# A change to a kernel

A Trainium2 kernel in raw Bass. Each change is traced through the code before it is run; then its result is given, and at the end why.

## The inputs

From the reference program:

~~~python
D_MODEL = 1024
BATCH = 1
SEQ = 128
DEPTH = 1
DEC_BATCH = 1
DEC_SEQ = 1024
PAST_LEN = 128
GRID_W = 64
HEAD_DIM = 64
ATTN_WIDTH = D_MODEL // 2
N_HEADS = ATTN_WIDTH // HEAD_DIM
N_KV_HEADS = max(N_HEADS // 4, 1)
Q_PER_KV = N_HEADS // N_KV_HEADS
KV_WIDTH = N_KV_HEADS * HEAD_DIM
CONV_WIDTH = D_MODEL - ATTN_WIDTH
CONV_K = 3
WINDOW = 128
BLOCK = 128
ROPE_BASE = 10000.0
AXIS_DIM = HEAD_DIM // 2
N_FREQ = AXIS_DIM // 2
N_GROUPS = 4
EXPERTS_PER_GROUP = 8
N_EXPERTS = N_GROUPS * EXPERTS_PER_GROUP
TOP_K = 2
D_EXPERT = D_MODEL // 4
IN_WIDTH = ATTN_WIDTH + 2 * KV_WIDTH + 3 * CONV_WIDTH
EPS = 1e-6
NEG = -1e30
SCALE = HEAD_DIM ** -0.5
kernel_name = "hybrid_swa_shortconv_hmoe_diffusion_step"
_drawn_inputs = setup_inputs
def setup_inputs(seed: int = 0) -> dict:
    key = jax.random.key(seed)
    ks = jax.random.split(key, 32)
    f32 = jnp.float32
    def nrm(k, shape, scale):
        return jax.random.normal(k, shape, f32) * scale
    L, D = DEPTH, D_MODEL
    return {
        "x_prompt": nrm(ks[0], (BATCH, SEQ, D), 1.0),
        "x_sample": nrm(ks[1], (DEC_BATCH, DEC_SEQ, D), 1.0),
        "cache_k": nrm(ks[2], (DEC_BATCH, DEPTH, PAST_LEN, N_KV_HEADS, HEAD_DIM), 1.0),
        "cache_v": nrm(ks[3], (DEC_BATCH, DEPTH, PAST_LEN, N_KV_HEADS, HEAD_DIM), 1.0),
        "c": nrm(ks[4], (DEC_BATCH, D), 1.0),
        "c_ctx": nrm(ks[5], (D,), 1.0),
        "w_mod": nrm(ks[6], (L, D, 6 * D), 0.5 * D ** -0.5),
        "b_mod": nrm(ks[7], (L, 6 * D), 0.02),
        "norm1_g": 1.0 + nrm(ks[8], (L, D), 0.02),
        "w_in": nrm(ks[9], (L, D, IN_WIDTH), D ** -0.5),
        "conv_w": nrm(ks[10], (L, CONV_K, CONV_WIDTH), CONV_K ** -0.5),
        "conv_b": nrm(ks[11], (L, CONV_WIDTH), 0.02),
        "sink": nrm(ks[12], (L, N_HEADS), 0.5),
        "attn_out_g": 1.0 + nrm(ks[13], (L, ATTN_WIDTH), 0.02),
        "conv_out_g": 1.0 + nrm(ks[14], (L, CONV_WIDTH), 0.02),
        "w_o": nrm(ks[15], (L, ATTN_WIDTH + CONV_WIDTH, D), (ATTN_WIDTH + CONV_WIDTH) ** -0.5),
        "norm2_g": 1.0 + nrm(ks[16], (L, D), 0.02),
        "w_coarse": nrm(ks[17], (L, D, N_GROUPS), D ** -0.5),
        "b_coarse": nrm(ks[18], (L, N_GROUPS), 0.01),
        "w_fine": nrm(ks[19], (L, D, N_EXPERTS), D ** -0.5),
        "b_fine": nrm(ks[20], (L, N_EXPERTS), 0.01),
        "w_gate": nrm(ks[21], (L, N_EXPERTS, D, D_EXPERT), D ** -0.5),
        "w_up": nrm(ks[22], (L, N_EXPERTS, D, D_EXPERT), D ** -0.5),
        "w_down": nrm(ks[23], (L, N_EXPERTS, D_EXPERT, D), D_EXPERT ** -0.5),
        "final_g": 1.0 + nrm(ks[24], (D,), 0.02),
    }
def setup_inputs(seed=0):
    import zlib
    import numpy as np
    out = dict(_drawn_inputs(seed))
    spreads = {}
    factors = {'norm1_g': 3.063,
     'conv_b': 8.0,
     'sink': 64.0,
     'attn_out_g': 8.0,
     'conv_out_g': 5.815,
     'norm2_g': 3.738,
     'b_coarse': 6.193,
     'b_fine': 8.0,
     'final_g': 8.106,
     'cache_k': 8.0,
     'cache_v': 8.0}
    for name, (base, spread) in spreads.items():
        noise = np.random.default_rng([zlib.crc32(name.encode()), seed]).standard_normal(out[name].shape)
        drawn = base * np.exp(spread * noise) if base else spread * noise
        out[name] = __import__('jax').numpy.asarray(drawn.astype(out[name].dtype))
    for name, factor in factors.items():
        out[name] = (out[name] * factor).astype(out[name].dtype)
    return out
~~~

## The kernel

This version passes the check below. Parts that the changes do not touch are left out, as marked.

~~~python
import concourse.bass as bass
from concourse import mybir
from contextlib import ExitStack
import numpy as np
P = 128
D = 1024
KD = D // P
N_LAT, N_CTX = 1024, 128
T = N_LAT + N_CTX
NT = T // P
NB = N_LAT // P
HD = 64
KV = 2
QG = 4
H = KV * QG
CG = 4
GROUPS, PER_GROUP = 4, 8
NE = GROUPS * PER_GROUP
TOPK = 2
FE = 256
# ... lines 21 to 30 left out
def build(nc, a):
# ... lines 32 to 35 left out
    ds = bass.ds
    root = ExitStack()
    def allocator(stack, side="left"):
        def sb(name, shape, dt=F32):
            return stack.enter_context(nc.sbuf_tensor(name, shape, dt, side=side))
        return sb
    def sem(name):
        return root.enter_context(nc.semaphore(name))
    class Chain:
        def __init__(self, eng, name):
            self.eng, self.sem, self.count = eng, sem(name), 0
        def link(self, ins):
            ins.then_inc(self.sem, 1)
            self.count = self.count + 1
            self.eng.wait_ge(self.sem, self.count)
# ... lines 51 to 54 left out
    def raw(ap):
        return ap.bitcast(F32)
# ... lines 57 to 61 left out
    with root:
        sb = allocator(root)
        PS = root.enter_context(nc.psum_tensor("PS", [P, 8, 512], F32))
# ... lines 65 to 69 left out
        before = sb("before", [P, P])
# ... lines 71 to 79 left out
        stack24 = ExitStack()
        sb24 = allocator(stack24)
        cat = sb24("cat", [P, KD, T])
        HALF, FC = KD // 2 * 2 * FE, FE // P
        def expert_weights(stack, suffix=""):
            return (allocator(stack)("gu_lo" + suffix, [P, 3, 2, HALF], F32R),
# ... lines 86 to 91 stand in the diff
            w_gu = allocator(same)("w_gu", [P, 3, 2, HALF])
        with ExitStack() as same:
            sb3 = allocator(same)
            wo_hi = sb3("wo_hi", [P, KD, D], F32R)
# ... lines 96 to 108 left out
            total = sb3("total", [P, 2, H])
# ... lines 110 to 118 left out
        folded = sb12("folded", [P, 2, 32])
# ... lines 120 to 134 left out
        s_folding = sem("s_folding")
# ... lines 136 to 174 left out
        s_masked = sem("s_masked")
        s_exp = sem("s_exp")
# ... lines 177 to 183 left out
        s_wog = sem("s_wog")
        s_wohi = sem("s_wohi")
# ... lines 186 to 196 left out
        with ExitStack() as st:
# ... lines 198 to 253 left out
            NBLK = NT
            NSTEP = NBLK * QG
# ... lines 256 to 334 left out
            def att_gpsimd(pool):
                for n in range(2):
                    pool.wait_ge(s_wi[n], 16)
                    pool.tensor_scalar(w_hi[n][:], w_raw[n][:], 1.0, 1.0, ALU.mult,
                                       ALU.mult).then_inc(s_whi, 1)
# ... lines 340 to 350 left out
                for c in range(2):
                    pool.dma_start(folded[:, c, :], mod_parts[c, :].rearrange("(q n) -> q n", n=32)
# ... lines 353 to 355 left out
                pool.wait_ge(s_foldin, 48)
                gain = norm2_fold[64:96, :].unsqueeze(1).to_broadcast([32, 2, 32])
                pool.tensor_tensor(gained[64:96, :, :], folded[64:96, :, :], gain,
                                   ALU.mult).then_inc(s_folding, 1)
# ... lines 360 to 368 stand in the diff
                    pool.dma_start(mod_g2[0, c * D:(c + 1) * D].rearrange("(q n) -> q n", n=32),
                                   folded[96:P, c, :]).then_inc(s_modrows, 16)
                pool.wait_ge(s_modrows, 64)
                def gain_rows(c):
                    pool.wait_ge(s_wo[c % 2], 16 * (c // 2 + 1))
                    pool.wait_ge(s_wohi, c + 1)
                    pool.tensor_scalar(wo_raw[c % 2][:], wo_raw[c % 2][:], out_g[:, c:c + 1], 1.0,
                                       ALU.mult, ALU.mult).then_inc(s_wog, 1)
                def low_rows(c, half):
                    cols = slice(half * 512, half * 512 + 512)
                    pool.wait_ge(s_wog, c + 1)
                    pool.tensor_tensor(wo_lo[:, c, cols], wo_raw[c % 2][:, cols], raw(wo_hi[:, c, cols]),
                                       ALU.subtract).then_inc(s_wolo, 1)
# ... lines 382 to 396 left out
            def att_scalar(act):
# ... lines 398 to 401 left out
                def square(t):
# ... lines 403 to 409 left out
                    act.activation(ssq[b][:, 1:2], ssq[b][:, 0:1], ACT.Sqrt, bias=eps_col[:],
                                   scale=1.0 / D).then_inc(s_std, 1)
                def high(n):
                    act.wait_ge(s_wi[n % 2], 16 * (n // 2 + 1))
                    act.wait_ge(s_proj, n - 1)
                    act.activation(w_hi[n % 2][:], w_raw[n % 2][:], ACT.Copy).then_inc(s_whi, 1)
# ... lines 416 to 420 left out
                def h_head(k):
                    act.activation(h_hi[:, k, 0:HEAD], cat[:, k, 0:HEAD], ACT.Copy,
                                   scale=s1[:, 0, k:k + 1]).then_inc(s_hhi, 1)
                def h_tail(k):
                    for c, tok in TAILS:
                        act.activation(h_hi[:, k, tok], cat[:, k, tok], ACT.Copy,
                                       scale=s1[:, c, k:k + 1]).then_inc(s_hhb, 1)
                def shift_high(half):
                    act.wait_ge(s_mcol, half + 3)
                    act.activation(h_hi[:, 4 * half:4 * half + 4, T:T + 2],
                                   PS[:, 6 + half, 0:8].rearrange("p (k c) -> p k c", c=2),
                                   ACT.Copy).then_inc(s_shifthi, 1)
# ... lines 433 to 465 left out
                def evict(s, out):
                    b = taken_a[0] % 2
                    act.activation(bias_a[:, b, :], shift_of(s), ACT.Copy).then_inc(s_abias, 1)
# ... lines 469 to 478 left out
                for n in range(2, NCONV):
# ... lines 480 to 487 left out
                    if n % 3 == 2:
                        act.wait_ge(s_taken, 2 * g + 1)
                        act.activation(y_sb[:], u_sb[:], ACT.Identity, bias=conv_b[:, g:g + 1],
                                       scale=conv_w[:, 3 * g + 1:3 * g + 2]).then_inc(s_y0, 1)
# ... lines 492 to 528 left out
                def wo_high(c):
                    act.wait_ge(s_wo[c % 2], 16 * (c // 2 + 1))
                    act.activation(wo_hi[:, c, :], wo_raw[c % 2][:], ACT.Copy,
                                   scale=out_g[:, c:c + 1]).then_inc(s_wohi, 1)
# ... lines 533 to 548 left out
            def att_vector(dve):
# ... lines 550 to 722 left out
                def rope_half(h):
                    cols = slice(h * 512, h * 512 + 512)
# ... lines 725 to 816 left out
            def att_tensor(pe):
                def turn(t):
# ... lines 819 to 823 left out
                    cols = xn[t % 2][:].rearrange("p (q k) -> p k q", k=KD)
# ... lines 825 to 971 left out
                def score(m):
                    b, g = m // QG, m % QG
                    if m >= 2:
                        pe.wait_ge(s_masked, 2 * m - 2)
# ... lines 976 to 1082 left out
        s_zero = sem("s_zero")
# ... lines 1084 to 1086 left out
        s_wd = [sem(f"s_wd{i}") for i in range(3)]
        stack45 = ExitStack()
        sb45 = allocator(stack45, "right")
        slotf = sb45("slotf", [P, TOPK, NT])
        entry = sb45("entry", [P, TOPK, NT, 2, NE])
        tab = sb45("tab", [P, NE], I32)
# ... lines 1093 to 1098 stand in the diff
            sb4 = allocator(st, "right")
            with ExitStack() as same:
                allocator(same, "right")("below_xrows", [P, 3 * D])
                xrows = allocator(same, "right")("xrows", [P, 3, D])
            with ExitStack() as same:
                allocator(same, "right")("below_gu_hi", [P, 6 * D])
                gu_hi0 = allocator(same, "right")("gu_hi0", [P, 2, HALF], F32R)
# ... lines 1106 to 1133 left out
            tot = sb4("tot", [P, NE])
# ... lines 1135 to 1149 left out
            def mix_sync(sp):
# ... lines 1151 to 1153 left out
                def load_d(n):
                    sp.dma_start(w_d[:, n % 3, :], a["w_down"][n]).then_inc(s_wd[n % 3], 16)
# ... lines 1156 to 1195 left out
            def mix_gpsimd(pool):
                def fold_squares(t):
                    pool.wait_ge(s_csq, t + 1)
                    four = csq[:].rearrange("p (g c) n -> p g c n", g=2)
                    pool.tensor_tensor(four[:, :, 0:2, :], four[:, :, 0:2, :],
                                       four[:, :, 2:4, :], ALU.add).then_inc(s_folded, 1)
                    pool.wait_ge(s_folded, 2 * t + 1)
                    pool.tensor_tensor(four[:, :, 0, :], four[:, :, 0, :],
                                       four[:, :, 1, :], ALU.add).then_inc(s_folded, 1)
# ... lines 1205 to 1220 left out
            def mix_scalar(act):
                def prepare(t):
                    act.wait_ge(s_o, t + 1)
                    act.activation(csq[:], tile(cat, t), ACT.Square).then_inc(s_csq, 1)
                    if t > 1:
                        prepare_high(t)
                def prepare_high(t):
                    act.activation(cat_hi[t % 2][:], tile(cat, t), ACT.Copy).then_inc(s_chi, 1)
                def group_std(t):
# ... lines 1230 to 1232 left out
                    act.activation(gstd[:], PS[:, 6 if t else 7, 0:2 * P:P], ACT.Sqrt, bias=eps_col[:],
                                   scale=2.0 / D).then_inc(s_gstd, 1)
# ... lines 1235 to 1250 left out
                def root(bias, scale_of, t):
                    act.activation(xss[:, 1:2], scale_of, ACT.Sqrt, bias=bias,
                                   scale=1.0 / D).then_inc(s_xstd, 1)
                def body(t):
# ... lines 1255 to 1261 left out
                    act.activation(halves(att[:]), ATT_BANKS, ACT.Copy,
                                   scale=grs[:, 0:1]).then_inc(s_att, 1)
# ... lines 1264 to 1275 left out
                def last_att(i):
# ... lines 1277 to 1279 left out
                    act.activation(att[:, HALF_COLS[i]], PS[:, i, :], ACT.Copy,
                                   scale=grs[:, 0:1]).then_inc(s_att, 1)
# ... lines 1282 to 1314 left out
            def mix_vector(dve):
                chain.eng = dve
                link = chain.link
# ... lines 1318 to 1384 left out
                def choose(b):
# ... lines 1386 to 1391 left out
                    dve.tensor_tensor(ce[:, tiles, :], coarse, spread(cmax[:, tiles], GROUPS),
                                      ALU.subtract).then_inc(s_rdve, 1)
# ... lines 1394 to 1405 left out
                    dve.tensor_tensor(both[:, tiles, :], oh[:, 0, tiles, :], oh[:, 1, tiles, :],
                                      ALU.add).then_inc(s_both, 1)
# ... lines 1408 to 1452 left out
                def add_table(b):
# ... lines 1454 to 1457 left out
                    else:
                        dve.wait_ge(s_tabread, b)
                        dve.tensor_tensor(tabacc[:], PS[:, 7, TABLE:TABLE + 2 * NE], tabacc[:],
                                          ALU.add).then_inc(s_tabread, 1)
# ... lines 1462 to 1474 left out
                def low_weights(h):
                    dve.wait_ge(s_hi, h + 1)
                    dve.tensor_tensor(gu_lo[:, 0, h, :], w_gu[:, 0, h, :], raw(gu_hi0[:, h, :]),
                                      ALU.subtract).then_inc(s_lo, 1)
# ... lines 1479 to 1489 left out
                dve.tensor_scalar(xss[:, 4:5], xss[:, 0:1], 1.0 / D, float(EPS),
                                  ALU.mult, ALU.add).then_inc(s_bias, 1)
# ... lines 1492 to 1504 left out
                link(dve.tensor_tensor(tot[:], PS[:, 1, 0:NE], tabacc[:, 0:NE], ALU.add))
                dve.tensor_scalar(no_slot[:], tot[:], 0.0, float(BIG), ALU.is_equal, ALU.mult
                                  ).then_inc(s_empty, 1)
                dve.wait_ge(s_empty, 1)
                dve.scalar_tensor_tensor(tab[:], tot[:], -1.0, no_slot[:], ALU.add, ALU.add
# ... lines 1510 to 1512 left out
                                  ).then_inc(s_tab, 1)
                weigh(6, 3, 3)
                low_weights(0)
# ... lines 1516 to 1521 stand in the diff
                dve.wait_ge(s_gatesum, 1)
                dve.tensor_tensor(gtab[:], PS[:, 2, 0:NE], tabacc[:, NE:2 * NE], ALU.add
                                  ).then_inc(s_tab, 1)
                low_weights(1)
            def main_group(pe, t, n, g):
# ... lines 1527 to 1533 left out
                if t == 0:
                    pe.wait_ge(s_masked, 2 * NT * QG - 2 + 2 * g)
# ... lines 1536 to 1554 left out
            def mix_tensor(pe):
# ... lines 1556 to 1652 left out
                placed(PS[:, 1, 0:NE], 3, slice(0, 1), first=False).then_inc(s_tabps, 1)
                pe.wait_ge(s_gate, 4)
                placed(PS[:, 2, 0:NE], 2, slice(1, 2), final=False)
                placed(PS[:, 2, 0:NE], 3, slice(1, 2), first=False).then_inc(s_gatesum, 1)
# ... lines 1657 to 1659 left out
        s_g2row = sem("s_g2row")
# ... lines 1661 to 1665 left out
        s_xhi = sem("s_xhi")
        s_xlo = sem("s_xlo")
        s_gu = sem("s_gu")
        s_silu = sem("s_silu")
# ... lines 1670 to 1675 stand in the diff
        s_shift = sem("s_shift")
        s_odone = sem("s_odone")
        s_oid = sem("s_oid")
# ... lines 1679 to 1685 stand in the diff
        s_heldhot, heldhot_base = s_hlb, 2 * KD
        s_yhi, yhi_base = s_hhi, KD
        s_ylo, ylo_base = s_s1, 4
        s_blend = sem("s_blend")
        s_x3, x3_base = s_tap, 4 * CG
# ... lines 1691 to 1695 left out
        LAP = (NE + 2) // 3
        HELD = NE - 1
        ORDER = [4, 5, 0, 1, 8, 6, 2, 3, 7]
        DVE_SUM = ORDER[1]
# ... lines 1700 to 1705 stand in the diff
            with ExitStack() as same:
                match = allocator(same, "right")("match", [P, TOPK, NT, P])
            sb6("xrows_again", [P, 3, D])
            sb6("gu_hi0_again", [P, 2, HALF], F32R)
            gu_hi = [gu_hi0, sb6("gu_hi1", [P, 2, HALF], F32R)]
            xT_hi = sb6("xT_hi", [P, 2, KD, P], F32R)
            xT_lo = sb6("xT_lo", [P, 2, KD, P], F32R)
            silu_g = sb6("silu_g", [P, FE])
            act_a = sb6("act_a", [P, FE])
# ... lines 1715 to 1720 stand in the diff
            fss = sb6("fss", [P, NT, 3])
            held_id = sb6("held_id", [P, 1])
            held_hi, held_lo = gu_hi[1][:, 0, 0:D], gu_hi[1][:, 1, 0:D]
            def held_rows(t):
# ... lines 1725 to 1741 left out
            with nc.Block() as block:
                @block.sync
                def _(sp):
# ... lines 1745 to 1750 left out
                    def load_d(n):
                        sp.dma_start(w_d[:, n % 3, :], a["w_down"][n]).then_inc(s_wd[n % 3], 16)
                    sp.wait_ge(s_gx[0], 16)
                    sp.dma_start(g2row[:].rearrange("p c n -> p (c n)"),
                                 mod_g2.to_broadcast([P, 2 * D])).then_inc(s_g2row, 16)
# ... lines 1756 to 1759 left out
                    for n in range(NE):
# ... lines 1761 to 1764 left out
                        if 1 <= n and n + 2 < NE:
                            sp.wait_ge(s_down, n)
                            load_d(n + 2)
                    def one_round(r):
                        def one_expert(e, m):
# ... lines 1770 to 1773 left out
                            sp.dma_start(w_d[:, 0, :],
                                         a["w_down"][ds(e, 1)].rearrange("a p n -> (a p) n")
                                         ).then_inc(s_wd[0], 16)
# ... lines 1777 to 1780 left out
                    sp.wait_ge(s_zero, 16)
                    for b in range(2):
                        sp.wait_ge(s_out[b], 16 * (NE // 2 - b))
                    for t in ORDER:
                        if t < 6:
                            sp.wait_ge(s_gu, 2 * (NE - [2, 1, 3][t // 2] + 1))
                        else:
                            sp.wait_ge(s_down, NE - [2, 1, 3][t - 6] + 1)
                        sp.dma_start(yt[:, t, :, :].rearrange("p k n -> p (k n)"),
                                     y_rows[2 * t * P:2 * (t + 1) * P, :].rearrange(
                                         "(p k) n -> p (k n)", k=TOPK)).then_inc(s_yt[t], 16)
# ... lines 1792 to 1797 left out
                def _(pool):
# ... lines 1799 to 1801 left out
                    pool.memset(yrows[:, 1, :], 0.0).then_inc(s_yclear, 1)
                    pool.wait_ge(s_yclear, yclear_base + 1)
                    pool.indirect_dma_start(
# ... lines 1805 to 1807 left out
                        oob_is_err=False).then_inc(s_zero, 16)
# ... lines 1809 to 1815 left out
                    def scatter(n):
                        pool.wait_ge(s_y, n + 1)
                        pool.indirect_dma_start(
# ... lines 1819 to 1821 left out
                            oob_is_err=False).then_inc(s_out[n % 2], 16)
# ... lines 1823 to 1828 left out
                    for b in range(2):
                        pool.wait_ge(s_out[b], 16 * (NE // 2 - b))
                    pool.sem_inc(s_odone, 1)
                    def one_round(r):
                        pool.wait_ge(s_tab, 4 * r + 8)
                        pool.sem_inc(s_pass, 1)
                        def one_expert(e, m):
                            pool.tensor_copy(oid[:, 0:1], tabg[:, ds(e, 1)]).then_inc(s_oid, 1)
                            pool.tensor_copy(oid[:, 1:2], tab[:, ds(e, 1)]).then_inc(s_oid, 1)
# ... lines 1838 to 1845 left out
                            pool.indirect_dma_start(
# ... lines 1847 to 1849 left out
                                oob_is_err=False).then_inc(s_out[0], 16)
                            pool.wait_ge(s_out[0], 16 * NE // 2 + 16 * m + 16)
# ... lines 1852 to 1854 left out
                    for t in POOL_SUMS:
                        pool.wait_ge(s_yt[t], yt_base + 16)
                        pool.tensor_tensor(yt[:, t, 0, :], yt[:, t, 0, :], yt[:, t, 1, :],
                                           ALU.add).then_inc(s_psum, 1)
                @block.scalar
                def _(act):
# ... lines 1861 to 1869 left out
                    def xhigh(n):
# ... lines 1871 to 1873 left out
                        act.activation(banked(xT_hi[:, n % 2, :, :]), PS[:, 3:5, :], ACT.Copy
                                       ).then_inc(s_xhi, 1)
                    def silu(n):
                        act.wait_ge(s_gu, 2 * n + 2)
                        if n >= 1:
                            act.wait_ge(s_a, n)
                        act.activation(silu_g[:], PS[:, n % 2, 0:FE], ACT.Silu).then_inc(s_silu, 1)
                    def turned(n):
# ... lines 1882 to 1890 stand in the diff
                    act.wait_ge(s_turnx, 1)
                    act.activation(xT_hi[:, 0, 4:8, :].rearrange("p k n -> p (k n)"), PS[:, 4, :],
                                   ACT.Copy).then_inc(s_xhi, 1)
# ... lines 1894 to 1912 stand in the diff
                        def one_expert(e, m):
                            act.wait_ge(s_wgu[0][0], 16 * LAP + 16 * m + 16)
                            act.activation(gu_hi[0][:], w_gu[:, 0, :, :], ACT.Copy
                                           ).then_inc(s_hi, 1)
                            act.wait_ge(s_turnx, NE + m + 1)
                            act.activation(banked(xT_hi[:, 0, :, :]), PS[:, 3:5, :], ACT.Copy
                                           ).then_inc(s_xhi, 1)
                            act.wait_ge(s_gu, 2 * NE + m + 1)
                            act.activation(silu_g[:], PS[:, 0, 0:FE], ACT.Silu).then_inc(s_silu, 1)
                            act.wait_ge(s_turna, NE + m + 1)
                            act.activation(aT[:, 0, :, :], PS[:, 2, 0:FE].rearrange(
                                "p (c n) -> p c n", c=FC), ACT.Copy).then_inc(s_aT, 1)
# ... lines 1925 to 1929 left out
                    act.wait_ge(s_out[0], 16 * NE // 2)
                    act.wait_ge(s_ylo, ylo_base + 1)
                    for i, t in enumerate(ORDER):
                        act.wait_ge(s_x3, x3_base + i + 1)
# ... lines 1934 to 1936 left out
                        act.activation(fss[:, t, 1:2], fss[:, t, 0:1], ACT.Sqrt, bias=eps_col[:],
                                       scale=1.0 / D).then_inc(s_fstd, 1)
                @block.vector
                def _(dve):
# ... lines 1941 to 1944 left out
                    link = chain.link
                    def low(n, h):
                        dve.wait_ge(s_hi, 2 * n + h + 1)
                        dve.tensor_tensor(gu_lo[:, n % 3, h, :], w_gu[:, n % 3, h, :],
                                          raw(gu_hi[n % 2][:, h, :]), ALU.subtract
                                          ).then_inc(s_lo, 1)
                    def xlow(n):
                        dve.wait_ge(s_xhi, n + 1)
                        dve.tensor_tensor(banked(xT_lo[:, n % 2, :, :]), PS[:, 3:5, :],
                                          banked(raw(xT_hi[:, n % 2, :, :])),
                                          ALU.subtract).then_inc(s_xlo, 1)
                    def product(n):
                        dve.wait_ge(s_silu, n + 1)
                        if n >= 1:
                            dve.wait_ge(s_turna, n)
# ... lines 1960 to 1973 stand in the diff
                        dve.tensor_tensor(halves(yrows[:, n % 2, :]), PS[:, 5:7, :],
                                          halves(yrows[:, n % 2, :]), ALU.mult).then_inc(s_y, 1)
                    def place(k):
                        return dve.tensor_tensor(
                            match[:, k, :, :], tiles(slot_id[:]), spread(slotf[:, k, :], P),
                            ALU.is_equal).then_inc(s_match, 1)
                    def read_table(done):
                        dve.wait_ge(s_tabps, done + 2)
                        dve.tensor_scalar(empty[:], PS[:, 7, 0:NE], 0.0, float(BIG), ALU.is_equal,
                                          ALU.mult).then_inc(s_empty, 1)
                        dve.wait_ge(s_empty, done)
                        dve.scalar_tensor_tensor(tab[:], PS[:, 7, 0:NE], -1.0, empty[:], ALU.add,
                                                 ALU.add).then_inc(s_tab, 1)
                        dve.wait_ge(s_tab, 4 * done - 3)
# ... lines 1988 to 1993 stand in the diff
                    dve.tensor_tensor(xT_lo[:, 0, 0:4, :].rearrange("p k n -> p (k n)"), PS[:, 3, :],
                                      raw(xT_hi[:, 0, 0:4, :]).rearrange("p k n -> p (k n)"),
                                      ALU.subtract).then_inc(s_frontlo, 1)
                    dve.wait_ge(s_xhi, 1)
                    dve.tensor_tensor(xT_lo[:, 0, 4:8, :].rearrange("p k n -> p (k n)"), PS[:, 4, :],
                                      raw(xT_hi[:, 0, 4:8, :]).rearrange("p k n -> p (k n)"),
                                      ALU.subtract).then_inc(s_xlo, 1)
                    low(1, 0)
                    xlow(1)
                    dve.wait_ge(s_g2row, 16)
# ... lines 2004 to 2025 stand in the diff
                        dve.scalar_tensor_tensor(
                            held_rows(t), slot_id[:], float(t * P),
                            held_id[:].to_broadcast([P, P]), ALU.add, ALU.is_equal
                            ).then_inc(s_heldhot, 1)
                    out(NE - 1)
                    dve.wait_ge(s_yhi, yhi_base + 1)
                    dve.tensor_tensor(held_lo, yrows[:, HELD % 2, :], raw(held_hi),
                                      ALU.subtract).then_inc(s_ylo, 1)
                    def one_round(r):
                        dve.wait_ge(s_odone, NE * r + 1)
                        dve.tensor_scalar(slotf[:], slotf[:], float(P), None, ALU.subtract
# ... lines 2037 to 2041 left out
                        def one_expert(e, m):
                            dve.wait_ge(s_odone, m + 1)
                            dve.tensor_copy(ogate[:], gtab[:, ds(e, 1)]).then_inc(s_ogate, 1)
                            dve.wait_ge(s_hi, 2 * NE + m + 1)
                            dve.tensor_tensor(gu_lo[:, 0, :, :], w_gu[:, 0, :, :],
                                              raw(gu_hi[0][:]), ALU.subtract
                                              ).then_inc(s_lo, 1)
                            dve.wait_ge(s_xhi, NE + m + 1)
                            dve.tensor_tensor(banked(xT_lo[:, 0, :, :]), PS[:, 3:5, :],
                                              banked(raw(xT_hi[:, 0, :, :])), ALU.subtract
                                              ).then_inc(s_xlo, 1)
                            dve.wait_ge(s_silu, NE + m + 1)
                            dve.wait_ge(s_ogate, 2 * m + 1)
# ... lines 2055 to 2066 stand in the diff
                                              halves(yrows[:, 0, :]), ALU.mult).then_inc(s_y, 1)
                        dve.wait_ge(s_tab, 4 * r + 8)
                        dve.sem_inc(s_pass, 1)
                        each_expert(dve, r, one_expert)
                    overflow(dve, one_round)
# ... lines 2072 to 2080 stand in the diff
                        dve.wait_ge(s_fr, fr_base + i + 1)
                        dve.scalar_tensor_tensor(yt[:, t, 0, :], yt[:, t, 0, :], fss[:, t, 2:3],
                                                 fg[:], ALU.mult, ALU.mult).then_inc(s_fin, 1)
                    dve.wait_ge(s_p7, p7_base + 16)
                    dve.wait_ge(s_yt[DVE_SUM], yt_base + 16)
                    dve.tensor_tensor(yt[:, DVE_SUM, 0, :], yt[:, DVE_SUM, 0, :],
                                      yt[:, DVE_SUM, 1, :], ALU.add).then_inc(s_dsum, 1)
# ... lines 2088 to 2093 left out
                def _(pe):
# ... lines 2095 to 2097 left out
                    def turn_x(n):
# ... lines 2099 to 2101 left out
                        cols = xrows[:, n % 3, :].rearrange("p (q k) -> p k q", k=KD)
# ... lines 2103 to 2108 left out
                    def products(o, hi, lo, x, h):
                        for k in range(4):
                            cols = slice(k * 2 * FE, (k + 1) * 2 * FE)
# ... lines 2112 to 2127 left out
                    def turn_a(n):
# ... lines 2129 to 2131 left out
                        cols = act_a[:].rearrange("p (q c) -> p c q", c=FC)
                        for c in range(FC):
                            o = n % 2 * FE + c * P
                            last = pe.transpose(PS[:, 2, o:o + P], cols[:, c, :], ident[:])
                        last.then_inc(s_turna, 1)
                    def down(n):
                        pe.wait_ge(s_aT, n + 1)
                        pe.wait_ge(s_wd[n % 3], 16 * (n // 3 + 1))
# ... lines 2140 to 2149 stand in the diff
                            for t in range(NT):
                                last = pe.matmul(
                                    PS[:, 7, 0:2 * NE], match[:, k, t, :],
                                    entry[:, k, t, :, :].rearrange("p a e -> p (a e)"),
                                    start=k == 0 and t == 0, stop=k == TOPK - 1 and t == NT - 1)
                        last.then_inc(s_tabps, 1)
                    turn_x(0)
                    for n in range(NE):
                        if n == HELD:
# ... lines 2159 to 2173 left out
                    def one_round(r):
                        pe.wait_ge(s_match, 2 * r + PLACED + 2)
                        table()
                        def one_expert(e, m):
                            pe.wait_ge(s_gx[0], 16 * LAP + 16 * m + 16)
                            cols = xrows[:, 0, :].rearrange("p (q k) -> p k q", k=KD)
# ... lines 2180 to 2196 left out
                            pe.wait_ge(s_wd[0], 16 * LAP + 16 * m + 16)
                            for half in range(2):
                                for c in range(FC):
                                    cols = slice(c * D + half * 512, c * D + half * 512 + 512)
# ... lines 2201 to 2203 left out
                            last.then_inc(s_down, 1)
# ... lines 2205 to 2208 left out
                    def from_rows(i, t, first):
                        if t in POOL_SUMS:
                            pe.wait_ge(s_psum, psum_base + POOL_SUMS.index(t) + 1)
# ... lines 2212 to 2223 left out
                    def from_held(i, t, first):
                        pe.wait_ge(s_heldhot, heldhot_base + t + 1)
                        pe.wait_ge(s_ylo, ylo_base + 1)
                        for half in range(2):
                            cols = slice(half * 512, half * 512 + 512)
# ... lines 2229 to 2236 left out
                    for i, t in enumerate(ORDER):
                        if i >= 4:
                            pe.wait_ge(s_x3, x3_base + i - 3)
# ... lines 2240 to 2247 left out
def kernel(**inputs):
# ... lines 2249 to 2251 left out
    def cols(v, n=P):
# ... lines 2253 to 2285 left out
    free, before, after = np.zeros((P, P)), np.where(m >= q, 0, NEG), np.where(m <= q, 0, NEG)
# ... lines 2287 to 2327 left out
~~~

## The check

Each version is built for the chip and then run in the instruction-level simulator with its race detector on. The run must end, and the outputs must be finite and agree with the reference within bounds. A version can fail by a data race, a semaphore race, a deadlock, NaN or inf, wrong values, a read of memory that it has not written, or a refusal by the build. The simulator fills memory that was never written with NaN and refuses most reads of bytes that still belong to an earlier tile.

## Change 1, to the kernel above

~~~diff
--- before.py
+++ after.py
@@ -86,6 +86,10 @@
                     allocator(stack)("w_d" + suffix, [P, 3, FC * D]))
         with ExitStack() as same:
             gu_lo, w_d = expert_weights(same)
+        with ExitStack() as same:
+            sbw = allocator(same)
+            sbw("below_wd_lo", [P, 3, 2, HALF])
+            wd_lo = sbw("wd_lo", [P, 3, FC * D], F32R)
         with ExitStack() as same:
             yt = allocator(same)("yt", [P, NT, TOPK, D])
         with ExitStack() as same:
@@ -360,9 +364,7 @@
                 pool.wait_ge(s_folding, 1)
                 pool.tensor_tensor(folded[64:96, :, :], gained[64:96, :, :], gain,
                                    ALU.add).then_inc(s_folding, 1)
-                pool.tensor_tensor(folded[96:P, 1, :], folded[96:P, 1, :], folded[96:P, 0, :],
-                                   ALU.subtract).then_inc(s_folding, 1)
-                pool.wait_ge(s_folding, 3)
+                pool.wait_ge(s_folding, 2)
                 for c in range(2):
                     pool.dma_start(mod_rows[c, :].rearrange("(q n) -> q n", n=32),
                                    folded[0:96, c, :]).then_inc(s_modrows, 16)
@@ -1093,6 +1095,7 @@
         tabg = sb45("tabg", [P, NE], I32)
         gtab = sb45("gtab", [P, NE])
         of_ctx = sb45("of_ctx", [P, NE])
+        no_ctx = sb45("no_ctx", [P, NE])
         tabacc = sb45("tabacc", [P, 2 * NE])
         count = sb45("count", [P, 1], I32)
         with ExitStack() as st:
@@ -1516,6 +1519,7 @@
                 counted(6, 3, PS[:, 0, 3 * NE:6 * NE])
                 link(dve.tensor_reduce(countf[:], run[:, NT, :], AX, ALU.max))
                 dve.tensor_copy(count[:], countf[:]).then_inc(s_count, 1)
+                dve.tensor_scalar(no_ctx[:], tot[:], float(TOPK * N_LAT), None, ALU.is_le)
                 dve.tensor_scalar(of_ctx[:], tot[:], float(TOPK * N_LAT), None, ALU.is_gt
                                   ).then_inc(s_tab, 1)
                 dve.wait_ge(s_count, 1)
@@ -1670,6 +1674,10 @@
         s_a = sem("s_a")
         s_turna = sem("s_turna")
         s_aT = sem("s_aT")
+        s_aThi, aThi_base = s_wohi, KD
+        s_aTlo, aTlo_base = s_wog, KD
+        s_dhi, dhi_base = s_exp, 2 * NSTEP
+        s_dlo, dlo_base = s_masked, 2 * NSTEP
         s_down = sem("s_down")
         s_y = sem("s_y")
         s_out = [sem(f"s_out{i}") for i in range(2)]
@@ -1679,7 +1687,7 @@
         s_ogate = sem("s_ogate")
         s_yt, yt_base = [*s_xload, s_mod_bias, s_cvec, s_ident, *s_rows], 16
         s_sum, sum_base = s_proj, IN_CHUNKS
-        s_psum, psum_base = s_folding, 3
+        s_psum, psum_base = s_folding, 2
         s_yclear, yclear_base = s_modclear, 1
         s_dsum, dsum_base = s_modp, 4
         s_heldid, heldid_base = s_hlo, KD
@@ -1700,6 +1708,9 @@
         POOL_SUMS = ORDER[2:7]
         with ExitStack() as st:
             expert_weights(st, "_held")
+            wd_hi = allocator(st)("wd_hi", [P, D], F32R)
+            aT_hi = allocator(st)("aT_hi", [P, 2, P], F32R)
+            aT_lo = allocator(st)("aT_lo", [P, 2, P], F32R)
             sb6 = allocator(st, "right")
             g2row = sb6("g2row", [P, 2, D])
             fg = sb6("fg", [P, D])
@@ -1715,6 +1726,7 @@
             aT = sb6("aT", [P, 2, FC, P])
             yrows = sb6("yrows", [P, 2, D])
             octx = sb6("octx", [P, 1])
+            onot = sb6("onot", [P, 1])
             empty = sb6("empty", [P, NE])
             oid = sb6("oid", [P, 2], I32)
             ogate = sb6("ogate", [P, 1])
@@ -1882,9 +1894,24 @@
                         act.wait_ge(s_turna, n + 1)
                         if n >= 2:
                             act.wait_ge(s_down, n - 1)
-                        act.activation(aT[:, n % 2, :, :], PS[:, 2, n % 2 * FE:n % 2 * FE + FE]
-                                       .rearrange("p (c n) -> p c n", c=FC), ACT.Copy
+                        act.activation(aT_hi[:, n % 2, :], PS[:, 2, n % 2 * FE:n % 2 * FE + P],
+                                       ACT.Copy).then_inc(s_aThi, 1)
+                        act.activation(aT[:, n % 2, 1, :],
+                                       PS[:, 2, n % 2 * FE + P:n % 2 * FE + FE], ACT.Copy
                                        ).then_inc(s_aT, 1)
+                    def down_high(n):
+                        act.wait_ge(s_wd[n % 3], 16 * (n // 3 + 1))
+                        if n:
+                            act.wait_ge(s_down, n)
+                        act.activation(wd_hi[:], w_d[:, n % 3, 0:D], ACT.Copy).then_inc(s_dhi, 1)
+                    def blend(n):
+                        if n >= 2:
+                            act.wait_ge(s_out[n % 2], 16 * (n // 2))
+                        if n == 1:
+                            act.wait_ge(s_zero, 16)
+                        act.activation(yrows[:, n % 2, :], g2row[:, 0, :], ACT.Identity,
+                                       bias=of_ctx[:, n:n + 1], scale=no_ctx[:, n:n + 1]
+                                       ).then_inc(s_blend, 1)
                     act.wait_ge(s_front, front_base + 1)
                     act.activation(xT_hi[:, 0, 0:4, :].rearrange("p k n -> p (k n)"), PS[:, 3, :],
                                    ACT.Copy).then_inc(s_fronthi, 1)
@@ -1894,19 +1921,27 @@
                     high(1, 0)
                     xhigh(1)
                     high(1, 1)
+                    act.wait_ge(s_g2row, 16)
                     for n in range(NE):
                         if n >= 1:
+                            down_high(n - 1)
                             turned(n - 1)
                         if n == 0:
                             silu(0)
                         if n + 2 < NE:
                             high(n + 2, 0)
+                        if n == HELD:
+                            blend(n - 1)
                         if n:
                             silu(n)
                         if n + 2 < NE:
                             xhigh(n + 2)
                             high(n + 2, 1)
+                        if 1 <= n < HELD:
+                            blend(n - 1)
+                    down_high(NE - 1)
                     turned(NE - 1)
+                    blend(NE - 1)
                     act.wait_ge(s_y, HELD + 1)
                     act.activation(held_hi, yrows[:, HELD % 2, :], ACT.Copy).then_inc(s_yhi, 1)
                     def one_round(r):
@@ -1960,14 +1995,15 @@
                         dve.scalar_tensor_tensor(act_a[:], silu_g[:], gtab[:, n:n + 1],
                                                  PS[:, n % 2, FE:2 * FE], ALU.mult, ALU.mult
                                                  ).then_inc(s_a, 1)
-                    def blend(n):
-                        if n >= 2:
-                            dve.wait_ge(s_out[n % 2], 16 * (n // 2))
-                        if n == 1:
-                            dve.wait_ge(s_zero, 16)
-                        dve.scalar_tensor_tensor(yrows[:, n % 2, :], g2row[:, 1, :], of_ctx[:, n:n + 1],
-                                                 g2row[:, 0, :], ALU.mult, ALU.add
-                                                 ).then_inc(s_blend, 1)
+                    def down_low(n):
+                        dve.wait_ge(s_dhi, dhi_base + n + 1)
+                        dve.tensor_tensor(wd_lo[:, n % 3, 0:D], w_d[:, n % 3, 0:D], raw(wd_hi[:]),
+                                          ALU.subtract).then_inc(s_dlo, 1)
+                    def turned_low(n):
+                        dve.wait_ge(s_aThi, aThi_base + n + 1)
+                        dve.tensor_tensor(aT_lo[:, n % 2, :], PS[:, 2, n % 2 * FE:n % 2 * FE + P],
+                                          raw(aT_hi[:, n % 2, :]), ALU.subtract
+                                          ).then_inc(s_aTlo, 1)
                     def out(n):
                         dve.wait_ge(s_blend, n + 1)
                         dve.wait_ge(s_down, n + 1)
@@ -1988,6 +2024,8 @@
                         dve.tensor_scalar(tabg[:], tab[:], 1, None, ALU.logical_shift_right
                                           ).then_inc(s_tab, 1)
                         dve.tensor_copy(gtab[:], PS[:, 7, NE:2 * NE]).then_inc(s_tab, 1)
+                        dve.tensor_scalar(no_ctx[:], PS[:, 7, 0:NE], float(TOPK * N_LAT), None,
+                                          ALU.is_le)
                         dve.tensor_scalar(of_ctx[:], PS[:, 7, 0:NE], float(TOPK * N_LAT), None,
                                           ALU.is_gt).then_inc(s_tab, 1)
                     dve.wait_ge(s_fronthi, fronthi_base + 1)
@@ -2004,22 +2042,24 @@
                     for n in range(NE):
                         if n >= 2:
                             out(n - 2)
+                        if n >= 1:
+                            down_low(n - 1)
                         if n + 1 < NE:
                             low(n + 1, 1)
                         if n == 0:
                             product(0)
+                        if n >= 1:
+                            turned_low(n - 1)
                         if n + 2 < NE:
                             low(n + 2, 0)
                         if n == HELD:
-                            blend(n - 1)
                             out(n - 1)
                         if n:
                             product(n)
                         if n + 2 < NE:
                             xlow(n + 2)
-                        if 1 <= n < HELD:
-                            blend(n - 1)
-                    blend(NE - 1)
+                    down_low(NE - 1)
+                    turned_low(NE - 1)
                     dve.tensor_copy(held_id[:], tabg[:, HELD:HELD + 1]).then_inc(s_heldid, 1)
                     dve.wait_ge(s_heldid, heldid_base + 1)
                     for t in range(NT):
@@ -2055,12 +2095,12 @@
                             dve.scalar_tensor_tensor(act_a[:], silu_g[:], ogate[:],
                                                      PS[:, 0, FE:2 * FE], ALU.mult, ALU.mult
                                                      ).then_inc(s_a, 1)
+                            dve.tensor_copy(onot[:], no_ctx[:, ds(e, 1)])
                             dve.tensor_copy(octx[:], of_ctx[:, ds(e, 1)]).then_inc(s_ogate, 1)
                             dve.wait_ge(s_ogate, 2 * m + 2)
                             dve.sem_inc(s_pass, 1)
-                            dve.scalar_tensor_tensor(yrows[:, 0, :], g2row[:, 1, :], octx[:],
-                                                     g2row[:, 0, :], ALU.mult, ALU.add
-                                                     ).then_inc(s_blend, 1)
+                            dve.tensor_scalar(yrows[:, 0, :], g2row[:, 0, :], onot[:], octx[:],
+                                              ALU.mult, ALU.add).then_inc(s_blend, 1)
                             dve.wait_ge(s_blend, NE + m + 1)
                             dve.wait_ge(s_down, NE + m + 1)
                             dve.tensor_tensor(halves(yrows[:, 0, :]), PS[:, 5:7, :],
@@ -2072,9 +2112,14 @@
                     def combine(i, t):
                         x = yt[:, t, 0, :].rearrange("p (k n) -> p k n", k=KD)
                         dve.wait_ge(s_sum, sum_base + i + 1)
-                        dve.tensor_tensor(x, PS[:, 2 * (i % 4):2 * (i % 4) + 2, :].rearrange(
-                            "p a (k n) -> p (a k) n", n=P), cat[:, :, t * P:(t + 1) * P], ALU.add
-                            ).then_inc(s_x3, 1)
+                        total = PS[:, 2 * (i % 4):2 * (i % 4) + 2, :].rearrange(
+                            "p a (k n) -> p (a k) n", n=P)
+                        if t == NT - 1:
+                            link(dve.tensor_tensor(x, total, g2row[:, 1, :].rearrange(
+                                "p (k n) -> p k n", k=KD), ALU.mult))
+                            total = x
+                        dve.tensor_tensor(x, total, cat[:, :, t * P:(t + 1) * P], ALU.add
+                                          ).then_inc(s_x3, 1)
                     def finish(i, t):
                         dve.wait_ge(s_fstd, fstd_base + i + 1)
                         dve.reciprocal(fss[:, t, 2:3], fss[:, t, 1:2]).then_inc(s_fr, 1)
@@ -2140,10 +2185,19 @@
                         if n >= 1:
                             pe.wait_ge(s_y, n)
                         for half in range(2):
-                            for c in range(FC):
-                                cols = slice(c * D + half * 512, c * D + half * 512 + 512)
-                                last = pe.matmul(PS[:, 5 + half, :], aT[:, n % 2, c, :],
-                                                 w_d[:, n % 3, cols], start=c == 0, stop=c == FC - 1)
+                            cols = slice(D + half * 512, D + half * 512 + 512)
+                            pe.matmul(PS[:, 5 + half, :], aT[:, n % 2, 1, :], w_d[:, n % 3, cols],
+                                      start=True, stop=False)
+                        pe.wait_ge(s_aTlo, aTlo_base + n + 1)
+                        pe.wait_ge(s_dlo, dlo_base + n + 1)
+                        for half in range(2):
+                            cols = slice(half * 512, half * 512 + 512)
+                            o = PS[:, 5 + half, :]
+                            pe.matmul(o, aT_hi[:, n % 2, :], wd_hi[:, cols], start=False, stop=False)
+                            pe.matmul(o, aT_hi[:, n % 2, :], wd_lo[:, n % 3, cols], start=False,
+                                      stop=False)
+                            last = pe.matmul(o, aT_lo[:, n % 2, :], wd_hi[:, cols], start=False,
+                                             stop=True)
                         last.then_inc(s_down, 1)
                     def table():
                         for k in range(TOPK):
~~~

### Trace

1. Hunks, in order.
   - `wd_lo` [P,3,FC*D] F32R is placed on the left above `below_wd_lo`.
   - The Pool subtraction on `folded[96:P,1,:]` goes, with the `s_folding` wait now 2.
   - `no_ctx` [P,NE] is added and written from `tot`.
   - Four semaphores are reused with bases: `s_wohi`, `s_wog`, `s_exp`, `s_masked`. `psum_base` becomes 2.
   - `wd_hi`, `aT_hi`, `aT_lo` and `onot` are allocated.
   - Scalar: `turned` is split in two, and `down_high` and `blend` are added.
   - Vector: `blend` is gone, and `down_low` and `turned_low` are added.
   - `read_table`, the overflow `one_expert` and `combine` change.
   - `down` uses plain fp32 for c=1 and a hi/lo split for c=0, in PSUM banks 5 and 6.

2. Where is `wd_lo`? HALF = 8//2*2*256 = 2048, so `gu_lo` is 3*2*2048*4 = 49152 bytes. `w_d` follows it, and `below_wd_lo` has the same 49152 bytes. So `wd_lo` lies exactly on `w_d`. `down_low` therefore writes `w_d - wd_hi` over its own input, element for element, under the F32R name that the matmul reads. `low` does the same over `w_gu`/`gu_lo`. Only columns 0:D are overwritten; c=1 at D:2D stays plain.

3. Reload of the slot: `load_d(n + 2)` follows `sp.wait_ge(s_down, n)`. Slot (n+2)%3 was expert n-1's, whose `down` is the n-th increment, so reads of `w_d` and `wd_lo` are over. The `yt` loads for t=6,7,8 wait for 31, 32 and 30 downs; the last users of slots 0, 1, 2 are experts 30, 31, 29. All match.

4. Folding: Pool now increments `s_folding` twice and waits 2; `psum_base` is 2. `folded[96:P]` is covered by `pool.wait_ge(s_foldin, 48)`, and four DMAs still give 64. `mod_g2` row 1 is now the context gain itself rather than a difference.

5. Gain algebra. `tot` is row+1, or 0 when empty. A latent row has `no_ctx`=1 and `of_ctx`=0, so `blend` gives g2row[0]. A context row (tot > 2048) gives 0*g+1 = 1, left ungained until `combine` multiplies tile NT-1 = 8 by `g2row[:, 1, :]`. Tile 8 is the 128 context tokens, the held expert's rows included. PS and g2row views are both [P,8,128] in feature order, with one PSUM operand. The in-place x is then read after `link`, which waits. Values hold.

6. Is `no_ctx` ready for ScalarE? It has no increment of its own. It precedes `of_ctx` on VectorE, and `blend(0)` comes after `silu(1)`, whose `act.wait_ge(s_a, n)` needs `product(0)`, many VectorE instructions later. Overflow copies `onot` before `octx` and waits on `s_ogate` for the later one; VectorE's queue is strict FIFO. `s_tab` still gains four per table. The wait for `g2row` was added: `act.wait_ge(s_g2row, 16)`.

7. `yrows` reuse. `blend(n)` keeps both moved waits: `s_out[n%2]` at 16*(n//2), and `s_zero` for n=1. blend(2) waits 16 on s_out[0], scatter 0. blend(30) waits 240, scatters 0 to 28. blend(31) waits 240 on s_out[1], scatters 1 to 29. `out(n)` waits `s_blend` n+1. ScalarE makes 32 increments; the overflow's start only after those were consumed.

8. Bases. `s_masked` ends at 72 by the passing wait 2*36-2+2*g at g=1, and 2*NSTEP = 72. `wo_high` and `gain_rows` count chunks to KD = 8 by name; their loops, and those of `s_exp`, are left out. No printed line contradicts a base.

9. Buffers. `wd_hi` is single: `down_high(n)` waits `s_down` ≥ n, so `down(n-1)` is over, and it had needed `down_low(n-1)`. `aT_hi[n%2]` waits s_down n-1, i.e. `down(n-2)`. `aT_lo[n%2]` is written in VectorE's trip n+1 after `out(n-1)` waited s_down n. PE waits s_aT, s_wd, s_aTlo and s_dlo before their operands.

10. Does the tighter order lock? Trip 1: ScalarE `down_high(0)` needs only the load; VectorE `down_low(0)`, then `turned_low(0)` after turn_a(0), which needs product(0) of trip 0. Middle trip 10: `down_high(9)` needs `down(8)`, whose inputs are trip 9 work; VectorE's `out(8)` asks for the same down at the top of its trip. Trip 31: `turned_low(30)` precedes `out(30)`, and `blend(30)` precedes `silu(31)`. The tail does down_high, turned, blend against down_low, turned_low, out. No cycle appears; PE's loop body is left out.

11. Accumulation: the c=1 matmuls start banks 5 and 6, and six F32R matmuls follow with start=False, stop on the last of each half. `pe.wait_ge(s_y, n)` frees the banks beforehand. Products hi*hi, hi*lo and lo*hi leave only a tiny lo*lo term.

12. Bank 2: `turned_low(n)` waits only `s_aThi`, which fires after the first of ScalarE's two reads. ScalarE's second read, `PS[:, 2, n % 2 * FE + P:...]`, may then run beside VectorE's read of the first half. No wait orders them. The Trainium skill's PSUM page counts two reads by different engines in one bank and quadrant as a collision on silicon. The bytes are disjoint and neither access writes, so an address-based data race is absent; whether the simulator checks reads against reads is not shown. PE's next write there follows: `product(n+1)` comes after `turned_low(n)` on VectorE.

13. Space. Left: cat 36864 + 73728 + 4096 + 1024 + 1024 = 116736. Right: g2row 8192, fg 4096, xrows 12288, gu_hi 32768, xT 16384, silu_g and act_a 2048, aT 2048, yrows 8192 = 86016. Small tiles add about 260, and sb45 about 5580. The sum is near 208600 of about 208 KiB. About 4.3 KiB remains for root tensors, partly unseen; `before` takes 512. This does not close, though nothing printed exceeds it.

14. New operands: ScalarE takes [P,1] bias and scale; VectorE's `onot` and `octx` are both F32. Both are legal.

15. Weighing: values, waits and aliases hold. The riskiest new access is the bank 2 read pair, which only `s_aThi` separates; byte-wise it is read against read, and the later writer is closed by VectorE's order before `product`. Space is second. The forecast is a pass, with a bank conflict report as the main alternative.

Verdict before the run: it passes the check (chance of passing: 64 in 100).

### Result

The version failed with a data race.

~~~text
PsumBankConflict: PSUM bank conflict (core 0): DVE READ(PS) and the earlier Activation READ(PS) both use PSUM bank 2, partitions 0-31, and nothing orders them: the earlier instruction is Activation instruction #322 and engine DVE is only synchronized with Activation instructions through #321.
Prior Instruction I-1888 : ACT Activation out=[dt.float32@aT_set+128:[[512, 128], [1, 128]]] in=[dt.float32@PS_set+1152:[[4096, 128], [1, 128]], 0, 1, 0] func=ActivationFunctionType.Copy  update:S[s_aT]++1
Current Instruction I-4167 : DVE TensorTensor wait:S[s_wohi]>=9 out=[dt.float32r@aT_lo_set:[[256, 128], [1, 128]]] in=[dt.float32@PS_set+1024:[[4096, 128], [1, 128]], dt.float32@aT_hi_set:[[256, 128], [1, 128]]] op=AluOpType.subtract  update:S[s_wog]++1
~~~

## Trying a fix

Step 12 found this. Activation #322 is the second read in `turned(0)`, updating `s_aT`; DVE's I-4167 is `turned_low(0)`, whose `s_wohi` >= 9 is `aThi_base + 1` and covers only #321. The repair also waits for `s_aT` before DVE reads bank 2.

~~~diff
--- before.py
+++ after.py
@@ -2002,4 +2002,5 @@
                     def turned_low(n):
                         dve.wait_ge(s_aThi, aThi_base + n + 1)
+                        dve.wait_ge(s_aT, n + 1)
                         dve.tensor_tensor(aT_lo[:, n % 2, :], PS[:, 2, n % 2 * FE:n % 2 * FE + P],
                                           raw(aT_hi[:, n % 2, :]), ALU.subtract
~~~

`s_aT` at n + 1 covers both ScalarE reads of trip n, so bank 2 is free before VectorE reads it. In the other direction, `turned(n+1)` needs `turn_a(n+1)`, behind `product(n+1)`, which follows `turned_low(n)`. No cycle arises, since ScalarE's two reads are adjacent with no wait between them. No count or space changes. The risk left is a later fault in the new `blend`, the in-place `wd_lo` or a reused base, all unreached so far. Chance of passing: 80 in 100.

The patched version passed the check.

The run confirms that one added wait on `s_aT` is enough for this check; the patched version was not run on a chip. It cures the fault and gives up only the overlap of VectorE's subtraction with ScalarE's second read. The `s_aThi` wait is now redundant. The forecast's "all unreached so far" is false: `down_low(0)`, with its in-place `wd_lo` write and `s_dhi` wait, precedes `turned_low(0)` on VectorE.

## Why change 1 failed

The rule is on the PSUM page of the Trainium skill: two engines in one bank and quadrant at once collide even when both read, and even at disjoint columns. Before the change only ScalarE read bank 2 in the expert loop, in one activation per expert. Its wait on `s_turna` put it after TensorE's writes; what TensorE waits for before its next writes there stands in left-out lines.

On a chip. The page measured ScalarE reads beside VectorE reads raising `PSUM_COLLISION`, with the colliding readers mostly getting wrong data. This kernel on a chip: not run.

The trace in hindsight. Step 12 found the exact pair, with "No wait orders them". It then left open whether the simulator checks reads against reads, though the page that it cited counts them as a collision. Step 15's statement that the waits hold is false. It discounted the pair again with "byte-wise it is read against read" and forecast a pass, with a bank conflict report only as the main alternative. The two `act.activation` calls, with `s_aThi` on the first, settled it before the run.

Step 13 left space open at about 4.3 KiB. The failing version reached the race detector, so the build accepted it, and the patched version alters no allocation. Its 116736 and 86016 recount correctly from the printed shapes; the remainder was an estimate.

Step 9's account of the reuse of `aT_hi` and `aT_lo` agrees with the printed waits and with the passing run.

To carry over. When a change gives a second engine an access to a PSUM bank, check that every access the first engine makes to that bank and quadrant is ordered either before it or after it, reads of other columns included; an increment on the first of two reads does not cover the second.
